# # Deferring the last step of the RWKV chunk-triangle inversion and its DRAM round trip until after the stick-breaking value projections

A Trainium2 kernel in Tile, reviewed for correctness before it was run.

## The reference

~~~python
import jax, jax.numpy as jnp
from jax import lax
import numpy as np
import math
D_MODEL = 1024
BATCH = 1
SEQ = 256
DEPTH = 1
CHUNK = 64
Q_BLOCK = 128
SB_HEADS = 8
SB_HEAD_DIM = 64
SB_WIDTH = SB_HEADS * SB_HEAD_DIM
RW_HEADS = 8
RW_HEAD_DIM = 64
RW_WIDTH = RW_HEADS * RW_HEAD_DIM
W_LORA = 64
A_LORA = 64
G_LORA = 128
GN_EPS = RW_HEAD_DIM * 1e-5
N_BRANCH = 2
SB_COLS = 3 * SB_WIDTH
RW_COLS = 3 * RW_WIDTH + W_LORA + A_LORA + G_LORA
GATE_COLS = N_BRANCH * D_MODEL
IN_COLS = SB_COLS + RW_COLS + GATE_COLS
D_FF = ((8 * D_MODEL + 3 * 256 - 1) // (3 * 256)) * 256
RMS_EPS = 1e-6
def rms_norm(x, g):
    xf = x.astype(jnp.float32)
    y = xf * lax.rsqrt(jnp.mean(xf * xf, axis=-1, keepdims=True) + RMS_EPS)
    return (y * g).astype(x.dtype)
def token_shift(p):
    return jnp.pad(p, ((0, 0), (1, 0), (0, 0)))[:, :-1]
def stick_breaking_attention(q, k, v):
    B, S, H, Dh = q.shape
    scale = Dh ** -0.5
    outs = []
    for i in range(S // Q_BLOCK):
        q0 = i * Q_BLOCK
        kv_len = q0 + Q_BLOCK
        qb = q[:, q0:kv_len]
        kb = k[:, :kv_len]
        vb = v[:, :kv_len]
        z = jnp.einsum('bqhd,bkhd->bhqk', qb, kb).astype(jnp.float32) * scale
        t_idx = q0 + jnp.arange(Q_BLOCK)[:, None]
        s_idx = jnp.arange(kv_len)[None, :]
        strict = s_idx < t_idx
        log_fail = jnp.where(strict, jax.nn.log_sigmoid(-z), 0.0)
        after = lax.cumsum(log_fail, axis=3, reverse=True) - log_fail
        w = jnp.where(strict, jnp.exp(jax.nn.log_sigmoid(z) + after), 0.0)
        outs.append(jnp.einsum('bhqk,bkhd->bqhd', w.astype(vb.dtype), vb))
    return jnp.concatenate(outs, axis=1)
def wkv7_scan(r, decay, k, v, kk, a):
    B, S, H, N = r.shape
    def to_chunks(t):
        return t.astype(jnp.float32).transpose(1, 0, 2, 3).reshape(S // CHUNK, CHUNK, B, H, N)
    def step(state, inp):
        r_t, w_t, k_t, v_t, kk_t, a_t = inp
        sa = jnp.einsum('bhvk,bhk->bhv', state, -kk_t)
        state = (state * w_t[:, :, None, :]
                 + sa[..., None] * (kk_t * a_t)[:, :, None, :]
                 + v_t[..., None] * k_t[:, :, None, :])
        return state, jnp.einsum('bhvk,bhk->bhv', state, r_t)
    def chunk_step(state, chunk_inp):
        return lax.scan(step, state, chunk_inp)
    state0 = jnp.zeros((B, H, N, N), jnp.float32)
    _, y = lax.scan(chunk_step, state0, tuple(to_chunks(t) for t in (r, decay, k, v, kk, a)))
    return y.reshape(S, B, H, N).transpose(1, 0, 2, 3)
def rwkv7_time_mix(p, mu, w0, w_up, a0, a_up, g_up, k_k, k_a, r_k, lnx_w, lnx_b):
    B, S, _ = p.shape
    H, N = RW_HEADS, RW_HEAD_DIM
    p = p + (token_shift(p) - p) * mu
    o1, o2, o3 = RW_WIDTH, 2 * RW_WIDTH, 3 * RW_WIDTH
    r, k, v = p[..., :o1], p[..., o1:o2], p[..., o2:o3]
    xw = p[..., o3:o3 + W_LORA]
    xa = p[..., o3 + W_LORA:o3 + W_LORA + A_LORA]
    xg = p[..., o3 + W_LORA + A_LORA:]
    w_raw = (w0 + jnp.tanh(xw) @ w_up).astype(jnp.float32)
    decay = jnp.exp(-jnp.exp(-jax.nn.softplus(-w_raw) - 0.5))
    a = jax.nn.sigmoid((a0 + xa @ a_up).astype(jnp.float32))
    g = jax.nn.sigmoid(xg) @ g_up
    kk = (k * k_k).astype(jnp.float32).reshape(B, S, H, N)
    kk = kk / jnp.maximum(jnp.linalg.norm(kk, axis=-1, keepdims=True), 1e-12)
    k = k.astype(jnp.float32) * (1.0 + (a - 1.0) * k_a)
    heads = lambda t: t.astype(jnp.float32).reshape(B, S, H, N)
    r_h, k_h, v_h = heads(r), heads(k), heads(v)
    y = wkv7_scan(r_h, heads(decay), k_h, v_h, kk, heads(a))
    mean = jnp.mean(y, axis=-1, keepdims=True)
    var = jnp.mean(jnp.square(y - mean), axis=-1, keepdims=True)
    y = ((y - mean) * lax.rsqrt(var + GN_EPS)).reshape(B, S, RW_WIDTH) * lnx_w + lnx_b
    bonus = (jnp.sum(r_h * k_h * r_k, axis=-1, keepdims=True) * v_h).reshape(B, S, RW_WIDTH)
    return ((y + bonus) * g).astype(p.dtype)
def first_inputs(seed: int = 0) -> dict:
    key = jax.random.key(seed)
    ks = jax.random.split(key, 24)
    L, D = DEPTH, D_MODEL
    nrm = lambda k_, shape, s: jax.random.normal(k_, shape, jnp.float32) * s
    return {
        "x": nrm(ks[0], (BATCH, SEQ, D), 1.0),
        "norm_mix_pre": 1.0 + nrm(ks[1], (L, D), 0.1),
        "w_in": nrm(ks[2], (L, D, IN_COLS), D ** -0.5),
        "b_gate": nrm(ks[3], (L, GATE_COLS), 0.1),
        "mu_rw": jax.random.uniform(ks[4], (L, RW_COLS), jnp.float32),
        "w0": jax.random.uniform(ks[5], (L, RW_WIDTH), jnp.float32, -6.0, 0.0),
        "w_up": nrm(ks[6], (L, W_LORA, RW_WIDTH), 0.1),
        "a0": nrm(ks[7], (L, RW_WIDTH), 0.1),
        "a_up": nrm(ks[8], (L, A_LORA, RW_WIDTH), 0.5 * A_LORA ** -0.5),
        "g_up": nrm(ks[9], (L, G_LORA, RW_WIDTH), G_LORA ** -0.5),
        "k_k": 0.85 + nrm(ks[10], (L, RW_WIDTH), 0.05),
        "k_a": 1.0 + nrm(ks[11], (L, RW_WIDTH), 0.05),
        "r_k": nrm(ks[12], (L, RW_HEADS, RW_HEAD_DIM), 0.1),
        "lnx_w": 1.0 + nrm(ks[13], (L, RW_WIDTH), 0.1),
        "lnx_b": nrm(ks[14], (L, RW_WIDTH), 0.02),
        "w_sb_out": nrm(ks[15], (L, SB_WIDTH, D), SB_WIDTH ** -0.5),
        "w_rw_out": nrm(ks[16], (L, RW_WIDTH, D), RW_WIDTH ** -0.5),
        "w_o": nrm(ks[17], (L, D, D), D ** -0.5),
        "norm_mix_post": 1.0 + nrm(ks[18], (L, D), 0.1),
        "norm_ffn_pre": 1.0 + nrm(ks[19], (L, D), 0.1),
        "w_ffn_gate": nrm(ks[20], (L, D, D_FF), D ** -0.5),
        "w_ffn_up": nrm(ks[21], (L, D, D_FF), D ** -0.5),
        "w_ffn_down": nrm(ks[22], (L, D_FF, D), D_FF ** -0.5),
        "norm_ffn_post": 1.0 + nrm(ks[23], (L, D), 0.1),
    }
def first_block(x, norm_mix_pre, w_in, b_gate, mu_rw, w0, w_up, a0, a_up, g_up, k_k, k_a, r_k,
              lnx_w, lnx_b, w_sb_out, w_rw_out, w_o, norm_mix_post, norm_ffn_pre,
              w_ffn_gate, w_ffn_up, w_ffn_down, norm_ffn_post):
    B, S, D = x.shape
    for l in range(DEPTH):
        h = rms_norm(x, norm_mix_pre[l])
        proj = h @ w_in[l]
        p_sb = proj[..., :SB_COLS]
        p_rw = proj[..., SB_COLS:SB_COLS + RW_COLS]
        gates = jax.nn.sigmoid(proj[..., SB_COLS + RW_COLS:] + b_gate[l])
        q = p_sb[..., :SB_WIDTH].reshape(B, S, SB_HEADS, SB_HEAD_DIM)
        k = p_sb[..., SB_WIDTH:2 * SB_WIDTH].reshape(B, S, SB_HEADS, SB_HEAD_DIM)
        v = p_sb[..., 2 * SB_WIDTH:].reshape(B, S, SB_HEADS, SB_HEAD_DIM)
        o_sb = stick_breaking_attention(q, k, v).reshape(B, S, SB_WIDTH)
        o_rw = rwkv7_time_mix(p_rw, mu_rw[l], w0[l], w_up[l], a0[l], a_up[l], g_up[l],
                              k_k[l], k_a[l], r_k[l], lnx_w[l], lnx_b[l])
        merged = (gates[..., :D] * (o_sb @ w_sb_out[l])
                  + gates[..., D:] * (o_rw @ w_rw_out[l]))
        x = x + rms_norm(merged @ w_o[l], norm_mix_post[l])
        h = rms_norm(x, norm_ffn_pre[l])
        f = (jax.nn.silu(h @ w_ffn_gate[l]) * (h @ w_ffn_up[l])) @ w_ffn_down[l]
        x = x + rms_norm(f, norm_ffn_post[l])
    return x
MEM_LEN = 256
ATT_WIDTH = D_MODEL // 2
HEAD_DIM = 64
N_ATT_HEADS = ATT_WIDTH // HEAD_DIM
CONV_WIDTH = D_MODEL - ATT_WIDTH
CONV_K = 3
DILATED_PATTERNS = ((128, 1), (512, 4), (2048, 16))
N_MEM_HEADS = 4
MEM_HEAD_DIM = D_MODEL // N_MEM_HEADS
D_FF_2 = 4 * D_MODEL
NORM_EPS = 1e-6
NEG_INF = -1e30
IN_COLS_2 = 3 * ATT_WIDTH + 3 * CONV_WIDTH
def rms_norm_2(x, g):
    xf = x.astype(jnp.float32)
    y = xf * lax.rsqrt(jnp.mean(xf * xf, axis=-1, keepdims=True) + NORM_EPS)
    return (y * g.astype(jnp.float32)).astype(x.dtype)
def dilated_window_attention(q, k, v, window, dilation):
    b, s, h, e = q.shape
    steps = window // dilation
    span = steps * dilation
    s_pad = -(-s // span) * span
    nb = s_pad // span
    pad = ((0, 0), (0, s_pad - s), (0, 0), (0, 0))
    def blocks(t):
        return jnp.pad(t, pad).reshape(b, nb, steps, dilation, h, e)
    def with_prev(t):
        prev = jnp.pad(t, ((0, 0), (1, 0), (0, 0), (0, 0), (0, 0), (0, 0)))[:, :-1]
        return jnp.concatenate([prev, t], axis=2)
    qb = blocks(q)
    kk = with_prev(blocks(k))
    vv = with_prev(blocks(v))
    scale = 1.0 / math.sqrt(e)
    scores = jnp.einsum('bnqrhe,bnkrhe->bnrhqk', qb, kk).astype(jnp.float32) * scale
    i = jnp.arange(steps)[:, None]
    j = jnp.arange(2 * steps)[None, :]
    band = (j >= i) & (j <= i + steps)
    has_prev = (jnp.arange(nb) > 0)[:, None, None]
    valid = band[None] & (has_prev | (j[None] >= steps))
    scores = jnp.where(valid[None, :, None, None], scores, NEG_INF)
    lse = jax.nn.logsumexp(scores, axis=-1)
    p = jnp.exp(scores - lse[..., None]).astype(v.dtype)
    o = jnp.einsum('bnrhqk,bnkrhe->bnqrhe', p, vv)
    o = o.reshape(b, s_pad, h, e)[:, :s]
    lse = jnp.transpose(lse, (0, 1, 4, 2, 3)).reshape(b, s_pad, h)[:, :s]
    return o, lse
def short_gated_conv(bg, cg, xc, conv_w):
    u = cg * xc
    up = jnp.pad(u, ((0, 0), (CONV_K - 1, 0), (0, 0)))
    s = u.shape[1]
    conv = sum(up[:, tap:tap + s] * conv_w[tap] for tap in range(CONV_K))
    return bg * conv
def hybrid_mixer(h, w_in, conv_w, g_attn_out, g_conv_out, w_out):
    b, s, _ = h.shape
    proj = h @ w_in
    q, k, v, bg, cg, xc = jnp.split(proj, 6, axis=-1)
    q = q.reshape(b, s, N_ATT_HEADS, HEAD_DIM)
    k = k.reshape(b, s, N_ATT_HEADS, HEAD_DIM)
    v = v.reshape(b, s, N_ATT_HEADS, HEAD_DIM)
    outs, lses = [], []
    for window, dilation in DILATED_PATTERNS:
        o, lse = dilated_window_attention(q, k, v, window, dilation)
        outs.append(o)
        lses.append(lse)
    mix_w = jax.nn.softmax(jnp.stack(lses, axis=0), axis=0)
    attn = jnp.einsum('pbsh,pbshe->bshe', mix_w, jnp.stack(outs, axis=0).astype(jnp.float32))
    attn = attn.astype(h.dtype).reshape(b, s, ATT_WIDTH)
    conv = short_gated_conv(bg, cg, xc, conv_w)
    merged = jnp.concatenate([rms_norm_2(attn, g_attn_out), rms_norm_2(conv, g_conv_out)], axis=-1)
    return merged @ w_out
def memory_cross_attention(h, mem_n, w_q_mem, w_kv_mem, w_o_mem):
    b, s, _ = h.shape
    q = (h @ w_q_mem).reshape(b, s, N_MEM_HEADS, MEM_HEAD_DIM)
    kv = mem_n @ w_kv_mem
    k, v = jnp.split(kv, 2, axis=-1)
    k = k.reshape(b, MEM_LEN, N_MEM_HEADS, MEM_HEAD_DIM)
    v = v.reshape(b, MEM_LEN, N_MEM_HEADS, MEM_HEAD_DIM)
    scores = jnp.einsum('bshe,bmhe->bhsm', q, k).astype(jnp.float32) / math.sqrt(MEM_HEAD_DIM)
    p = jax.nn.softmax(scores, axis=-1).astype(v.dtype)
    o = jnp.einsum('bhsm,bmhe->bshe', p, v).reshape(b, s, D_MODEL)
    return o @ w_o_mem
def squared_relu_mlp(h, w_up, w_down):
    a = jax.nn.relu(h @ w_up)
    return (a * a) @ w_down
def second_inputs(seed: int = 0) -> dict:
    key = jax.random.key(seed)
    ks = jax.random.split(key, 17)
    f32 = jnp.float32
    def dense(k, fan_in, shape, gain=1.0):
        return jax.random.normal(k, shape, f32) * (gain * fan_in ** -0.5)
    def gain(k, n):
        return 1.0 + 0.02 * jax.random.normal(k, (n,), f32)
    return {
        "x": jax.random.normal(ks[0], (BATCH, SEQ, D_MODEL), f32),
        "mem": jax.random.normal(ks[1], (BATCH, MEM_LEN, D_MODEL), f32),
        "g_mix": gain(ks[2], D_MODEL),
        "w_in": dense(ks[3], D_MODEL, (D_MODEL, IN_COLS_2)),
        "conv_w": dense(ks[4], CONV_K, (CONV_K, CONV_WIDTH)),
        "g_attn_out": gain(ks[5], ATT_WIDTH),
        "g_conv_out": gain(ks[6], CONV_WIDTH),
        "w_out": dense(ks[7], D_MODEL, (D_MODEL, D_MODEL), 0.5),
        "g_xattn": gain(ks[8], D_MODEL),
        "g_mem": gain(ks[9], D_MODEL),
        "w_q_mem": dense(ks[10], D_MODEL, (D_MODEL, D_MODEL)),
        "w_kv_mem": dense(ks[11], D_MODEL, (D_MODEL, 2 * D_MODEL)),
        "w_o_mem": dense(ks[12], D_MODEL, (D_MODEL, D_MODEL), 0.5),
        "g_mlp": gain(ks[13], D_MODEL),
        "w_up": dense(ks[14], D_MODEL, (D_MODEL, D_FF_2)),
        "w_down": dense(ks[15], D_FF_2, (D_FF_2, D_MODEL), 0.5),
        "g_final": gain(ks[16], D_MODEL),
    }
def second_block(x, mem, g_mix, w_in, conv_w, g_attn_out, g_conv_out, w_out,
              g_xattn, g_mem, w_q_mem, w_kv_mem, w_o_mem,
              g_mlp, w_up, w_down, g_final):
    for _ in range(DEPTH):
        x = x + hybrid_mixer(rms_norm_2(x, g_mix), w_in, conv_w, g_attn_out, g_conv_out, w_out)
        x = x + memory_cross_attention(rms_norm_2(x, g_xattn), rms_norm_2(mem, g_mem),
                                       w_q_mem, w_kv_mem, w_o_mem)
        x = x + squared_relu_mlp(rms_norm_2(x, g_mlp), w_up, w_down)
    return rms_norm_2(x, g_final)
def setup_inputs(seed=0):
    out = dict(first_inputs(seed))
    for name, value in second_inputs(seed + 1).items():
        if name != "x":
            out[name + "_2"] = value
    return out
def reference(
    x, norm_mix_pre, w_in, b_gate, mu_rw, w0, w_up, a0, a_up, g_up, k_k, k_a, r_k, lnx_w, lnx_b,
    w_sb_out, w_rw_out, w_o, norm_mix_post, norm_ffn_pre, w_ffn_gate, w_ffn_up, w_ffn_down,
    norm_ffn_post, mem_2, g_mix_2, w_in_2, conv_w_2, g_attn_out_2, g_conv_out_2, w_out_2,
    g_xattn_2, g_mem_2, w_q_mem_2, w_kv_mem_2, w_o_mem_2, g_mlp_2, w_up_2, w_down_2, g_final_2,
):
    x = first_block(
        x, norm_mix_pre, w_in, b_gate, mu_rw, w0, w_up, a0, a_up, g_up, k_k, k_a, r_k, lnx_w,
        lnx_b, w_sb_out, w_rw_out, w_o, norm_mix_post, norm_ffn_pre, w_ffn_gate, w_ffn_up,
        w_ffn_down, norm_ffn_post,
    )
    return second_block(
        x, mem_2, g_mix_2, w_in_2, conv_w_2, g_attn_out_2, g_conv_out_2, w_out_2, g_xattn_2,
        g_mem_2, w_q_mem_2, w_kv_mem_2, w_o_mem_2, g_mlp_2, w_up_2, w_down_2, g_final_2,
    )
_drawn_inputs = setup_inputs
def setup_inputs(seed=0):
    import zlib
    import numpy as np
    out = dict(_drawn_inputs(seed))
    spreads = {}
    factors = {'lnx_b': 4.558,
     'g_mix_2': 6.088,
     'g_attn_out_2': 8.0,
     'g_conv_out_2': 8.0,
     'g_xattn_2': 8.0,
     'g_mem_2': 8.0,
     'g_mlp_2': 7.439,
     'g_final_2': 2.725}
    for name, (base, spread) in spreads.items():
        noise = np.random.default_rng([zlib.crc32(name.encode()), seed]).standard_normal(out[name].shape)
        drawn = base * np.exp(spread * noise) if base else spread * noise
        out[name] = __import__('jax').numpy.asarray(drawn.astype(out[name].dtype))
    for name, factor in factors.items():
        out[name] = (out[name] * factor).astype(out[name].dtype)
    return out
~~~

## The kernel before

This version passed the check below.

Parts that the change does not touch are left out, as marked.

~~~python
import math
from contextlib import ExitStack
import concourse.bass as bass
import concourse.tile as tile
from concourse import mybir
from concourse._compat import with_exitstack
F32 = mybir.dt.float32
F32R = mybir.dt.float32r
BF16 = mybir.dt.bfloat16
AF = mybir.ActivationFunctionType
ALU = mybir.AluOpType
AX = mybir.AxisListType
PSUM = bass.MemoryType.PSUM
DRAM = bass.MemoryType.DRAM
P = 128
T = 256
D = 1024
KC = D // P
KS = 4
FFN_FIRST = [("w_ffn_gate", 0), ("w_ffn_up", 0), ("w_ffn_gate", 1), ("w_ffn_up", 1)]
SW = KS * 256
AHEAD = 3
HD = 64
NH = 8
NP = NH // 2
CH = 64
FF = 2816
NEG = -1e30
EPS = 1e-6
PHASE = 192
GN_EPS = HD * 1e-5
VECS = [
# ... lines 33 to 37 left out
VOFF = {}
# ... lines 39 to 42 left out
NVEC = _o
CONSTS = [
# ... lines 45 to 48 left out
COFF = {}
# ... lines 50 to 53 left out
NCST = _o
NRES = COFF["eyeT"][0]
WEIGHTS = {
# ... lines 57 to 61 left out
}
def slabs(rows, cols, width=256):
    out, off, per = [], 0, SW // width
    for c in range(0, cols, width):
        for k in range(0, rows // P, per):
            m = min(per, rows // P - k)
            out.append((off, k, m, c))
            off += P * m * width
# ... lines 70 to 74 left out
class Net:
    def __init__(self, ctx, tc, io):
# ... lines 77 to 82 left out
        pool = lambda name, bufs=1, **k: ctx.enter_context(tc.tile_pool(name=name, bufs=bufs, **k))
        self.keep = pool("keep")
        self.cst = self.keep.tile([P, NRES], F32, name="cst")
        self.vec = self.keep.tile([P, NVEC], F32, name="vec")
        self.small = self.keep.tile([P, 8], F32, name="small")
        self.ones = self.keep.tile([P, P], F32, name="ones")
        self.pr = pool("wraw", 3)
        self.ph = pool("whi", 4)
        self.pl = pool("wlo", 4)
        acts = pool("acts")
        self.shift(acts, PHASE)
        self.xh = acts.tile([P, KC, T], F32R, name="xh")
        self.xl = acts.tile([P, KC, T], F32R, name="xl")
        self.zh = acts.tile([P, NP, T], F32R, name="zh")
        self.zl = acts.tile([P, NP, T], F32R, name="zl")
    def shift(self, pool, bytes_):
        t = pool.tile([P, bytes_ // 4], F32, name="shift")
        self.nc.gpsimd.memset(t[:, 0:1], 0.0)
    def psum(self, ctx, **bufs):
        for k, b in bufs.items():
            p = ctx.enter_context(self.tc.tile_pool(name=f"{k}{b}", bufs=b, space=PSUM, reuse_waits="tile"))
# ... lines 104 to 107 left out
    def load_c(self, pool, name):
        o, w = COFF[name]
        t = pool.tile([P, w], F32, name=name)
# ... lines 111 to 115 left out
    def _chain(self, ins):
        if self.last_table is not None:
            self.tc.add_manual_dep(
# ... lines 119 to 144 left out
    def slab(self, name, i):
# ... lines 146 to 148 left out
        raw = self.pr.tile([P, SW], F32, tag="wraw", name="wraw")
        hi = self.ph.tile([P, SW], F32R, tag="whi", name="whi")
        lo = self.pl.tile([P, SW], F32R, tag="wlo", name="wlo")
        nc.sync.dma_start(raw[:, :w], self.io[name][off:off + P * w].rearrange("(p n) -> p n", p=P))
        nc.scalar.copy(hi[:, :w], raw[:, :w])
        nc.vector.tensor_sub(lo[:, :w], raw[:, :w], hi[:, :w].bitcast(F32))
# ... lines 155 to 162 left out
    def together(self, groups, xh, xl, between=None):
        banks = [self.bank() for _ in groups]
        for b in range(blocks(groups[0][0])):
            if b == 1 and between is not None:
                between()
            for ps, (name, g) in zip(banks, groups):
                self.block(ps, name, g, b, xh, xl, False)
        return banks
    def tokens(self, name, g, xh, xl):
        banks = [self.bank().rearrange("p c t -> p (c t)") for _ in range(2)]
        per, count = blocks(name), WEIGHTS[name][0] // P
        for b in range(per):
            hi, lo, k0, m = self.next_slab(name, g * per + b)
            for t, ps in enumerate(banks):
                tt = slice(t * P, (t + 1) * P)
                for k in range(m):
                    kk = k0 + k
# ... lines 180 to 190 left out
    def bank(self):
        return self.pmm.tile([P, 2, T], F32, tag="mm", name="mm")
    def block(self, ps, name, g, b, xh, xl, tok):
# ... lines 194 to 198 left out
        for c in range(cols):
            cc = slice(c * P, (c + 1) * P)
            for k in range(m):
                for t, (w, a) in enumerate(((hi, xh), (hi, xl), (lo, xh))):
# ... lines 203 to 210 left out
    def ax(self, name):
        return self.pax.tile([P, 512], F32, tag="ax", name=name)
    def sx(self, name):
        return self.psx.tile([P, 512], F32, tag="sx", name=name)
    def zz(self, name):
        return self.pzz.tile([P, 2, 512], F32, tag="zz", name=name)
# ... lines 217 to 223 left out
    def sumsq(self, pool, s, acc):
        sq = pool.tile([P, 2, T], F32, tag="t2", name="sq", bufs=self.t2)
# ... lines 226 to 228 left out
        a2 = pool.tile([P, 2, T], F32, tag="t2", name="sqa", bufs=self.t2)
# ... lines 230 to 234 left out
    def rstd_sum(self, pool, parts, width, tag, square=None, turned=False):
# ... lines 236 to 240 left out
        lg = pool.tile([P, T], F32, tag="t1", name="lg", bufs=1)
        r = pool.tile([P, T], F32, tag=tag, name=tag)
        self.act(lg, ps[:, :T], AF.Ln, bias=self.eps, scale=1.0 / width)
        self.act(r, lg, AF.Exp, scale=-0.5)
        if square is not None:
            self.act(square, lg, AF.Exp, scale=-1.0)
        return r
    def rstd_tok(self, pool, parts, width, square=None, out=None):
        pr = self.ax("rtok")
        for i, p in enumerate(parts):
            for t in range(2):
                self.mm(pr[:, t:t + 1], p[:, t * P:(t + 1) * P], self.ones[:, 0:1],
                        start=i == 0 and t == 0)
        rt = pool.tile([P, 2], F32, name="rt") if out is None else out
        self.act(rt, pr[:, 0:2], AF.Ln, bias=self.eps, scale=1.0 / width)
        if square is not None:
            self.act(square, rt, AF.Exp, scale=-1.0)
        self.act(rt, rt, AF.Exp, scale=-0.5)
        return rt
# ... lines 260 to 277 left out
    def normed(self, pool, src, r, gname, hi, lo):
        for i, s in enumerate(src):
            h = pool.tile([P, 2, T], F32, tag="t2", name="nh", bufs=self.t2)
# ... lines 281 to 284 left out
def staggered(count, *stages, apart=1):
    n = len(stages)
    for s in range(count + n - 1):
        for k, stage in zip(range(n - 1, -1, -1), stages):
            if 0 <= s - k < count:
                stage(s - k)
# ... lines 291 to 297 left out
def network(ctx, tc, io, out):
# ... lines 299 to 326 left out
    tmp = ctx.enter_context(tc.tile_pool(name="tmp", bufs=1, reuse_waits="tile"))
    n.psum(ctx, mm=4, ax=4)
    res = ctx.enter_context(tc.tile_pool(name="res", bufs=1, reuse_waits="tile"))
    n.x = res.tile([P, KC, T], F32, name="x")
    nc.scalar.dma_start(n.x.rearrange("p c t -> p (c t)"), io["x"])
    with ExitStack() as mid:
        mem = mid.enter_context(tc.tile_pool(name="mem", bufs=1, reuse_waits="tile"))
        kT = [mem.tile([P, KC, T], F32R, name=f"kT{i}") for i in range(2)]
        vm = [mem.tile([P, 2, D], F32R, name=f"vm{i}") for i in range(2)]
        with tc.tile_pool(name="wide", bufs=1, reuse_waits="tile") as wide:
# ... lines 337 to 346 left out
def first(n):
    nc, tc = n.nc, n.tc
    with ExitStack() as ctx:
        tmp = ctx.enter_context(tc.tile_pool(name="tmp1", bufs=1))
# ... lines 351 to 353 left out
        one = ctx.enter_context(tc.tile_pool(name="one", bufs=1))
        n.shift(one, 608)
        s4 = ctx.enter_context(tc.tile_pool(name="s4", bufs=14))
        dr = ctx.enter_context(tc.tile_pool(name="dr", bufs=1, space=DRAM))
        n.shift(ctx.enter_context(tc.tile_pool(name="gap", bufs=1)), 640)
        def S(name, *shape):
            return s4.tile([P, *(shape or (NP, T))], F32, tag="s4", name=name)
        def B(name, *shape):
            return b4.tile([P, *(shape or (NP, T))], F32, tag="b4", name=name)
        xin = [S("x0"), S("x1")]
        for i in range(2):
            nc.sync.dma_start(xin[i].rearrange("p c t -> p (c t)"), n.io["x"][:, i * 1024:(i + 1) * 1024])
            n.fetch(1)
        nc.scalar.dma_start(n.vec, n.io["vec"])
# ... lines 368 to 370 left out
        xg = start.enter_context(tc.tile_pool(name="xg", bufs=1))
        gh = xg.tile([P, KC, T], F32R, name="gh")
        gl = xg.tile([P, KC, T], F32R, name="gl")
# ... lines 374 to 381 left out
        omu = one.tile([P, 14], F32, name="omu")
        o = VOFF["mu_rw"]
        nc.vector.tensor_scalar(omu, n.vec[:, o:o + 14], -1.0, 1.0, op0=ALU.mult, op1=ALU.add)
        oka = one.tile([P, NP], F32, name="oka")
        o = VOFF["k_a"]
        nc.vector.tensor_scalar(oka, n.vec[:, o:o + NP], -1.0, 1.0, op0=ALU.mult, op1=ALU.add)
        pad = [one.tile([P, 2, 272], F32, tag="pad", name=f"pad{i}", bufs=2) for i in range(2)]
# ... lines 389 to 393 left out
        def shifted(g, dst, d0, scale=None, swapped=False):
# ... lines 395 to 398 left out
            t = pad[g % 2]
            out = dst[:, d0:d0 + 2, :]
            y = tmp.tile([P, 2, T], F32, tag="c2", name="y", bufs=3) if swapped else out
            for c in range(2):
# ... lines 403 to 416 left out
        shifted(0, xs, 0, r)
        nc.sync.dma_start(n.cst, n.io["cst"][:, :NRES])
        nc.sync.dma_start(lora, n.io["lora"])
        nc.sync.dma_start(gup, n.io["g_up"])
        nc.sync.dma_start(w0b, n.io["w0"].rearrange("(o f) -> o f", o=1).to_broadcast([P, 512]))
        kf = S("k")
        shifted(1, kf, 0, r)
# ... lines 424 to 426 left out
        b4 = ctx.enter_context(tc.tile_pool(name="b4", bufs=8))
# ... lines 428 to 430 left out
        for h in range(2):
            ps = n.ax("wraw")
            n.mm(ps, xs[0:64, 0, h * P:(h + 1) * P], lora[0:64, :])
            wr = tmp.tile([P, 512], F32, tag="c2", name="wr", bufs=3)
# ... lines 435 to 454 left out
        EP = s4.tile([P, 4 * NP, CH + 1], F32, tag="rv", name="EP", bufs=3)
        nc.vector.memset(EP[:, :, 0:1], 1.0)
        EN = S("EN")
# ... lines 458 to 472 left out
        pend = one.tile([P, NP, 4], F32, name="pend")
# ... lines 474 to 477 left out
        for i in range(2):
            ps = n.ax("kss")
            ksq = tmp.tile([P, 2, T], F32, tag="c2", name="ksq", bufs=3)
            nc.scalar.activation(ksq, kk[:, 2 * i:2 * i + 2, :], AF.Square)
            n.mm(ps, n.c("blk"), ksq)
            cl = tmp.tile([P, 2, T], F32, tag="c2", name="cl", bufs=3)
# ... lines 484 to 487 left out
        AR = [S(f"AR{h}", NP, 2, P) for h in range(2)]
# ... lines 489 to 501 left out
        KB = [S(f"KB{h}", NP, 2, 2, CH) for h in range(2)]
        RX = [S(f"R{h}", NP, 2, P) for h in range(2)]
        BK = [S(f"BK{h}", NP, 2, P) for h in range(2)]
# ... lines 505 to 520 left out
        rT, vT = (s4.tile([P, NP, T], F32, tag="rv", name=k, bufs=3) for k in "rv")
# ... lines 522 to 549 left out
                                           op0=ALU.add, op1=ALU.mult)
            nc.scalar.activation(gT[:, j, :], gT[:, j, :], AF.Copy, scale=n.v("lnx_w", j))
        park = dr.tile([2, P, NP * T], F32, name="park")
        flat = lambda t: t.rearrange("p j c -> p (j c)")
        nc.sync.dma_start(park[0], flat(gT))
        nc.sync.dma_start(park[1], flat(gb))
        MG = [[S(f"MG{h}{q}", NP, 2, P) for q in range(2)] for h in range(2)]
        Y0 = S("Y0")
        scrM = dr.tile([2, NH, 4, 32, 32], F32, name="scrM")
        both = lambda c: n.c(c).rearrange("p (o x) -> p o x", o=1).to_broadcast([P, 2, 2 * P])
        for h in range(2):
            for q in range(2):
                pn = [n.ax("mgnh") for _ in range(2)]
                for i in range(2):
                    for c in range(2):
                        cc = slice(64 * c, 64 * c + 64)
                        for r_ in range(2):
                            rr = slice(64 * r_, 64 * r_ + 64)
                            o = pn[r_][:, i * T:(i + 1) * T].rearrange("p (a s) -> p a s", a=2)[:, :, cc]
                            n.mm(o, KB[h][rr, 2 * q + i, c].rearrange("p k s -> p (k s)"),
                                 AR[h][rr, 2 * q + i, :, cc], start=i == 0 and c == 0)
                nh = []
                for r_ in range(2):
                    ps = pn[r_].rearrange("p (i x) -> p i x", i=2)
                    nc.vector.tensor_mul(MG[h][q][:, r_:NP:2].rearrange("p i a s -> p i (a s)"), ps,
                                         both("wmask"))
                    nh.append(tmp.tile([P, 2, 2, P], F32, tag="c2", name="nhm", bufs=3))
                    nc.vector.tensor_mul(nh[r_].rearrange("p i a s -> p i (a s)"), ps, both("kmask"))
                for b in range(4):
                    bb = slice(32 * b, 32 * b + 32)
                    nc.sync.dma_start(scrM[h, 4 * q:4 * q + 4, b].rearrange("u i t -> i u t"),
                                      MG[h][q][bb, :, 0, bb])
                psn = [n.sx("nv") for _ in range(2)]
                halves = [(i, r_, slice(64 * r_, 64 * r_ + 64)) for i in range(2) for r_ in range(2)]
                for i, r_, rr in halves:
                    n.mm(psn[i][:, rr], nh[r_][:, i, 0, :], Vt[:, h, 2 * q + i, rr], start=r_ == 0)
                for i, r_, rr in halves:
                    n.mm(psn[i][rr, P:2 * P], Vt[:, h, 2 * q + i, rr], nh[r_][:, i, 1, :], start=False)
                for i in range(2):
                    j = 2 * q + i
                    nc.scalar.copy(RX[h][:, j, 1, :], psn[i][:, 0:P])
                    nc.scalar.copy(Y0[:, j, h * P:(h + 1) * P], psn[i][:, P:2 * P])
        qs, ks, vs_ = B("qs"), B("ks"), B("vs", 2, 512)
        for g in range(2):
            ps = n.group("w_sb", g, n.xh, n.xl)
            nc.scalar.activation(qs[:, 2 * g:2 * g + 2, :], ps, AF.Copy, scale=HD ** -0.5)
        for g in range(2):
            ps = n.group("w_sb", 2 + g, n.xh, n.xl)
            nc.scalar.copy(ks[:, 2 * g:2 * g + 2, :], ps)
        def sb_v(g):
            ps = n.group("w_sb", 4 + g, n.xh, n.xl, tok=True)
            nc.vector.tensor_copy(vs_[:, :, g * 256:(g + 1) * 256], ps)
        Q = s4.tile([P, 2, 528], F32, tag="rv", name="Q", bufs=3)
        qf = Q.rearrange("p g x -> p (g x)")
        for e in range(2):
            nc.sync.dma_start(qf[64 * e:64 * e + 64, :1024], scrM.rearrange("h u b i t -> (h u b) (i t)"))
        nc.vector.memset(qf[:, 0:1024:33], 1.0)
        diag = Q[:, :, :512].rearrange("p g (i t) -> p g i t", t=32)
        TF = one.tile([P, 2, 272], F32, tag="pad", name="TF", bufs=2)
        aux = one.tile([P, 2, 272], F32, tag="pad", name="aux", bufs=2)
        tf = TF.rearrange("p g x -> p (g x)")
        nc.gpsimd.memset(tf, 0.0)
        for e in range(2):
            for g in range(2):
                o = 272 * g + 8 * e
                nc.gpsimd.memset(tf[64 * e:64 * e + 64, o:o + 33 * 7 + 1:33], 1.0)
        tri = TF[:, :, :256].rearrange("p g (r t) -> p g r t", t=32)
        for t in range(1, 16):
            pr = tmp.tile([P, 2, 8, 16], F32, tag="c2", name="pr", bufs=3)
            q = diag[:, :, 0:t + 1, t:t + 1].rearrange("p g i o -> p g o i").to_broadcast([P, 2, 8, t + 1])
            nc.vector.tensor_mul(pr[:, :, :, :t + 1], tri[:, :, :, :t + 1], q)
            nc.vector.tensor_reduce(tri[:, :, :, t:t + 1], pr[:, :, :, :t + 1], axis=AX.X, op=ALU.add)
        scrX = dr.tile([64, 2, 128], F32, name="scrX")
        own, wq = (aux[:, g, :128].rearrange("p (r t) -> p r t", t=16) for g in range(2))
        nc.scalar.copy(own, tri[:, 1, :, :16])
        low16 = S("low16", 16, 16)
        for e in range(2):
            nc.sync.dma_start(scrX[:, e, :], own[64 * e:64 * e + 64].rearrange("p r t -> p (r t)"))
        for e in range(2):
            nc.sync.dma_start(low16[64 * e:64 * e + 64].rearrange("p i t -> p (i t)"),
                              scrX.rearrange("x e y -> x (e y)"))
        full = tf[:, :512].rearrange("p (g r t) -> p g r t", g=2, t=32)
        square = qf[:, :512].rearrange("p (i t) -> p i t", t=32)[:, :, 16:]
        def rows(dst, left, right):
            for r in (0, 4):
                pr = S("prw", 4, 16, 16)
                nc.vector.tensor_mul(
                    pr, left[:, r:r + 4, :].rearrange("p r (o i) -> p r o i", o=1).to_broadcast([P, 4, 16, 16]),
                    right.rearrange("p (o i) t -> p o t i", o=1).to_broadcast([P, 4, 16, 16]))
                nc.vector.tensor_reduce(dst[:, r:r + 4, :].rearrange("p r (t o) -> p r t o", o=1), pr,
                                        axis=AX.X, op=ALU.add)
        rows(wq, full[:, 0, :, :16], square)
        rows(full[:, 0, :, 16:], wq, low16)
        scrT = dr.tile([2, NH, 4, 32, 32], F32, name="scrT")
        sT = scrT.rearrange("h u b (g e r) t -> e (h u b) g (r t)", g=2, e=2)
        for e in range(2):
            nc.sync.dma_start(sT[e], tf[64 * e:64 * e + 64, :512].rearrange("p (g x) -> p g x", g=2))
        TT = [S(f"TT{h}", NH, P) for h in range(2)]
        low = n.c("low32").rearrange("p (o c) -> p o c", o=1).to_broadcast([P, NP, P])
        for h in range(2):
            nc.gpsimd.memset(TT[h], 0.0)
            for b in range(4):
                bb = slice(32 * b, 32 * b + 32)
                nc.sync.dma_start(TT[h][bb, :, bb], scrT[h, :, b, :, :].rearrange("u i t -> i u t"))
            for q in range(2):
                nc.vector.tensor_mul(MG[h][q][:, :, 0, :], MG[h][q][:, :, 0, :], low)
        sbf = tmp.tile([P, 384], F32, tag="t30", name="sbf", bufs=4)
        o, w = COFF["sbmask"]
        nc.scalar.dma_start(sbf, n.io["cst"][:, o:o + w])
        sbm = one.tile([P, 384], BF16, name="sbm")
        nc.scalar.copy(sbm, sbf)
        idb = one.tile([P, P], BF16, name="idb")
        nc.scalar.copy(idb, n.c("ident"))
        sh = b4.tile([P, NP, T], F32R, tag="b4", name="sh")
        sl = b4.tile([P, NP, T], F32R, tag="b4", name="sl")
        pz, zm = {}, {}
        half = [slice(64 * r_, 64 * r_ + 64) for r_ in range(2)]
        def sb_scores(j):
            p = pz[j] = n.zz("pz")
            for o, kc, qc in ((slice(0, T), slice(0, P), slice(0, T)), (slice(T, T + P), slice(P, T), slice(P, T))):
                for r_, rr in enumerate(half):
                    n.mm(p[:, r_, o], ks[rr, j, kc], qs[rr, j, qc], start=kc.start == 0)
            for r_ in range(2):
                n.mm(p[:, r_, :384], idb, sbm, start=False)
            z = tmp.tile([P, 2, 384], F32, tag="t30", name="zm", bufs=4)
            ab = tmp.tile([P, 2, 384], F32, tag="t30", name="ab", bufs=4)
            nc.scalar.activation(ab, p[:, :, :384], AF.Abs)
            n.act(ab, ab, AF.Exp, scale=-1.0)
            n.act(ab, ab, AF.Ln, bias=n.one)
            nc.vector.scalar_tensor_tensor(z, p[:, :, :384], 0.0, ab, op0=ALU.max, op1=ALU.add)
            zm[j] = z, ab
        def sb_weights(j):
            p, (z, ab) = pz[j], zm[j]
            for r_ in range(2):
                n.mm(p[:, r_, :384], n.c("suffix"), z[:, r_, :], start=False)
            for r_ in range(2):
                n.mm(p[:, r_, P:T], n.c("negones"), z[:, r_, T:384], start=False)
            n.act(ab, p[:, :, :384], AF.Exp)
        def sb_values(j):
            wt = zm[j][1]
            po = n.sx("po")
            for t, o, wc in ((0, slice(0, T), slice(0, T)), (1, slice(P, T), slice(T, 384))):
                for r_, rr in enumerate(half):
                    i = 2 * j + r_
                    n.mm(po[rr, o], vs_[:, t, 64 * i:64 * i + 64], wt[:, r_, wc], start=t == 0)
            of = tmp.tile([P, T], F32, tag="c2", name="of", bufs=3)
            nc.vector.tensor_copy(of, po[:, :T])
            n.split(of, sh[:, j, :], sl[:, j, :])
        early.close()
        n.psum(sb, zz=2, sx=2)
        n.weave(staggered(NP, sb_values, sb_weights, sb_scores, apart=2))
        sb_v(0)
        sb_v(1)
        gr = [B(f"gate{i}") for i in range(4)]
        def gate(g, final):
            i, h = g // 2, 2 * (g % 2)
            ps = n.group("w_gate", g, n.xh, n.xl)
            if final:
                sig(g, ps)
            else:
                nc.scalar.copy(gr[i][:, h:h + 2, :], ps)
        def sig(g, src=None):
            i, h = g // 2, 2 * (g % 2)
            for c in range(2):
                o = gr[i][:, h + c, :]
                n.act(o, o if src is None else src[:, c, :], AF.Sigmoid, bias=n.v("b_gate", 2 * g + c))
        for g in range(4):
            gate(g, False)
        n.unweave()
        sb.close()
        n.psum(late, ax=6)
        n.table("sigmoid_and_others")
        for g in range(4):
            sig(g)
        SA = [s4.tile([P, 2, NP, P], F32, tag="rv", name=f"SA{i}", bufs=3) for i in range(3)]
        Sd = [SA[i][:, 0] for i in range(3)]
        Ac = [SA[i][:, 1] for i in range(2)]
        for i in range(3):
            nc.gpsimd.memset(SA[i][:, :2 if i < 2 else 1], 0.0)
        def solve(h):
            X, px, xs, ys = RX[h], {}, {}, {}
            for q in range(2):
                px[q] = n.ax("px")
                for i in range(4):
                    u = 4 * q + i
                    n.mm(px[q][:, i * P:(i + 1) * P].rearrange("p (a s) -> p a s", a=2),
                         TT[h][:, u, :], X[:, u // 2, :, 64 * (u % 2):64 * (u % 2) + 64],
                         start=i == 0)
                xs[q] = tmp.tile([P, 4, P], F32, tag="c2", name="x0", bufs=3)
                (nc.vector.tensor_copy if q else nc.scalar.copy)(
                    xs[q].rearrange("p i s -> p (i s)"), px[q])
            yield
            for q in range(2):
                py = n.ax("py")
                for i in range(4):
                    n.mm(py[:, i * P:(i + 1) * P], MG[h][q][:, i, 0, :], xs[q][:, i, :], start=i == 0)
                ys[q] = tmp.tile([P, 4, P], F32, tag="t30", name="y1", bufs=4)
                (nc.vector.tensor_copy if q else nc.scalar.copy)(
                    ys[q].rearrange("p i s -> p (i s)"), py)
            yield
            for q in range(2):
                for i in range(4):
                    n.mm(px[q][:, i * P:(i + 1) * P], TT[h][:, 4 * q + i, :], ys[q][:, i, :], start=False)
                src = px[q].rearrange("p (j r a s) -> p j r a s", j=2, r=2, a=2)
                for i in range(2):
                    for r_ in range(2):
                        (nc.scalar.copy if r_ else nc.vector.tensor_copy)(
                            X[:, 2 * q + i, :, 64 * r_:64 * r_ + 64], src[:, i, r_])
            yield
            pg = n.ax("pg")
            py = n.ax("pgu")
            for j in range(NP):
                for a, ps in enumerate((pg, py)):
                    for r_, rr in enumerate(half):
                        n.mm(ps[rr, j * P:(j + 1) * P], X[:, j, a, rr],
                             MG[h][j // 2][:, 2 * (j % 2) + r_, 1, :], start=j == 0)
            hh = slice(h * P, (h + 1) * P)
            nc.vector.tensor_sub(AR[h][:, :, 1, :], AR[h][:, :, 1, :],
                                 pg.rearrange("p (j s) -> p j s", j=NP))
            nc.vector.tensor_add(Y0[:, :, hh], py.rearrange("p (j s) -> p j s", j=NP), Y0[:, :, hh])
        e64 = n.c("eye64").rearrange("p (o s) -> p o s", o=1).to_broadcast([P, NP, CH])
        def state(c, prev):
            h, cc = c // 2, slice(CH * (c % 2), CH * (c % 2) + CH)
            oc = slice(CH - CH * (c % 2), P - CH * (c % 2))
            X = RX[h]
            pb, pk = n.ax("pb"), n.ax("pk")
            if prev is not None:
                pa = n.ax("pa")
            for j in range(NP):
                jj = slice(j * P, (j + 1) * P)
                n.mm(pk[:, jj], BK[h][oc, j, 1, :], Vt[oc, h, j, :], start=j == 0)
                n.mm(pb[:, jj], BK[h][cc, j, 0, :], X[cc, j, 1, :], start=j == 0)
                if prev is not None:
                    n.mm(pa[:, jj], X[cc, j, 0, :], BK[h][cc, j, 0, :], start=j == 0)
            if prev is not None:
                for r_, rr in enumerate(half):
                    nc.vector.tensor_sub(
# ... lines 787 to 796 left out
        def outputs(h):
            cs = [c for c in (2 * h, 2 * h + 1) if c > 0]
            ps = n.ax("ys")
            w = len(cs) * CH
            tt = slice(cs[0] * CH, (h + 1) * P)
            for j in range(NP):
                for i, c in enumerate(cs):
# ... lines 804 to 834 left out
        def normalized():
            n.table("natural_log_exp_and_others")
            yc, gw, gb = S("yc"), S("gw"), S("gb")
            nc.sync.dma_start(flat(gw), park[0])
            nc.sync.dma_start(flat(gb), park[1])
            oh, ol = norm["o"] = [s4.tile([P, NP, T], F32R, tag="s4", name=k) for k in ("oh", "ol")]
            pv = {}
            for i in range(2):
                ii = slice(2 * i, 2 * i + 2)
                ps = n.ax("mean")
                n.mm(ps, n.c("blk"), Y0[:, ii, :])
# ... lines 846 to 848 left out
                sq = tmp.tile([P, 2, T], F32, tag="c2", name="ysq", bufs=3)
# ... lines 850 to 852 left out
            for i in range(2):
                ii = slice(2 * i, 2 * i + 2)
                yi = yc[:, ii, :]
                ps = n.ax("var")
                n.mm(ps, n.c("blk"), pv[i])
                lv = tmp.tile([P, 2, T], F32, tag="t30", name="lgv", bufs=4)
# ... lines 859 to 876 left out
        for g in range(4):
            ps = n.group("w_rw_out", g, oh, ol)
            gg = slice(2 * (g % 2), 2 * (g % 2) + 2)
            t = tmp.tile([P, 2, T], F32, tag="t2", name="mt", bufs=n.t2)
            nc.vector.tensor_mul(t, ps, gr[2 + g // 2][:, gg, :])
# ... lines 882 to 884 left out
def branch_add(n, tmp, pool, w, hi, lo, gname, filler, after, side=False):
    nc = n.nc
    f = pool.tile([P, KC, T], F32, tag="f", name="f")
# ... lines 888 to 898 left out
    filler()
    for i, (a, b) in enumerate(zip(pairs(f), pairs(n.x))):
        nc.vector.tensor_mul(a, a, r)
        nc.vector.tensor_add(b, b, a)
# ... lines 903 to 906 left out
def ffn(n, tmp, wide, filler):
    nc, tc = n.nc, n.tc
    with tc.tile_pool(name="ffn", bufs=1, reuse_waits="tile") as pool:
# ... lines 910 to 914 left out
        fh = pool.tile([P, FF // P, T], F32R, name="fh")
        fl = pool.tile([P, FF // P, T], F32R, name="fl")
        for g in range(FF // 256):
            pg = banks[2 * g] if g < 2 else n.group("w_ffn_gate", g, n.xh, n.xl)
            s = tmp.tile([P, 2, T], F32, tag="t2", name="s", bufs=n.t2)
# ... lines 920 to 922 left out
            m = tmp.tile([P, 2, T], F32, tag="t2", name="m", bufs=n.t2)
# ... lines 924 to 928 left out
def memory(n, mem, wide, tmp, kT, vm):
    nc = n.nc
    m = wide.tile([P, KC, T], F32, tag="f", name="mraw")
    nc.scalar.dma_start(m.rearrange("p c t -> p (c t)"), n.io["mem"])
    mh = mem.tile([P, KC, T], F32R, name="memh")
    ml = mem.tile([P, KC, T], F32R, name="meml")
# ... lines 935 to 938 left out
    def kv(g, ps=None):
        ps = n.group("w_kv_mem_2", g, mh, ml, tok=g >= 4, ps=ps)
        if g < 4:
            k = tmp.tile([P, 2, T], F32, tag="t2", name="k", bufs=n.t2)
            nc.vector.tensor_mul(k, ps, r)
            n.split(k, kT[0][:, 2 * g:2 * g + 2, :], kT[1][:, 2 * g:2 * g + 2, :])
        else:
            cc = slice((g - 4) * 256, (g - 3) * 256)
            for t in range(2):
                nc.scalar.activation(vm[0][:, t, cc], ps[:, t, :], AF.Copy, scale=rt[:, t:t + 1])
# ... lines 949 to 951 left out
def hybrid(n, tmp, kv):
    nc, tc = n.nc, n.tc
    with ExitStack() as ctx:
        pool = ctx.enter_context(tc.tile_pool(name="hyb", bufs=1, reuse_waits="tile"))
        yh = pool.tile([P, KC, T], F32R, name="yh")
        yl = pool.tile([P, KC, T], F32R, name="yl")
        r2 = pool.tile([P, T], F32, name="r2")
# ... lines 959 to 965 left out
        q = pool.tile([P, NP, T], F32, name="q2")
        k = pool.tile([P, NP, T], F32, name="k2")
        v = pool.tile([P, 2, 512], F32, name="v2")
# ... lines 969 to 973 left out
        at = pool.tile([P, NP, T], F32, name="at")
        dil = n.load_c(pool, "dil").rearrange("p (h s) -> p h s", h=2)
        ws, wts = {}, {}
        half = [slice(64 * r_, 64 * r_ + 64) for r_ in range(2)]
        def scores(j):
            pz = [n.ax("pz") for _ in range(2)]
            for o, qc, kc in ((slice(0, P), slice(0, P), slice(0, P)), (slice(P, P + T), slice(P, T), slice(0, T))):
                for r_, rr in enumerate(half):
                    n.mm(pz[r_][:, o], q[rr, j, qc], k[rr, j, kc], start=o.start == 0)
            w = ws[j] = pool.tile([P, 2, 384], F32, tag="t30", name="w", bufs=3)
            st = pool.tile([P, 2, 8], F32, tag="st2", name="st2", bufs=2)
            parts = [(r_, h, slice(P * h, P + T * h)) for r_ in range(2) for h in range(2)]
            for r_, h, cols in parts:
                wc, sc = w[:, r_, cols], st[:, r_, :]
# ... lines 988 to 994 left out
        def turned(j):
            wt = wts[j] = pool.tile([P, 2, 384], F32, tag="t30", name="wt2", bufs=3)
# ... lines 997 to 1001 left out
        def values(j):
            wt = wts[j]
            po = n.bank().rearrange("p c t -> p (c t)")
            for t, o, wc in ((0, slice(0, T), slice(0, T)), (1, slice(P, T), slice(T, 384))):
                for r_, rr in enumerate(half):
                    i = 2 * j + r_
# ... lines 1008 to 1020 left out
        bg = pool.tile([P, NP, T], F32, name="bg")
        cg = pool.tile([P, NP, T], F32, name="cg")
        u = pool.tile([P, NP, T + 2], F32, name="u")
        cv = pool.tile([P, NP, T], F32, name="cv")
# ... lines 1025 to 1031 left out
        for g in range(2):
            gg = slice(2 * g, 2 * g + 2)
            ps = n.group("w_in_2", 10 + g, n.xh, n.xl)
            nc.vector.tensor_mul(u[:, gg, 2:], ps, cg[:, gg, :])
# ... lines 1036 to 1048 left out
def cross(n, tmp, kT, vm, kv):
    nc, tc = n.nc, n.tc
    with ExitStack() as ctx:
        pool = ctx.enter_context(tc.tile_pool(name="xat", bufs=1, reuse_waits="tile"))
        oh = pool.tile([P, KC, T], F32R, name="xoh")
        ol = pool.tile([P, KC, T], F32R, name="xol")
# ... lines 1055 to 1059 left out
        rn = pool.tile([P, 2], F32, name="rn")
        nc.vector.tensor_scalar(rn, rt, -1.0, None, op0=ALU.mult)
        qh, ql, ws, wts = {}, {}, {}, {}
        for h in range(4):
            qh[h] = pool.tile([P, 2, T], F32R, tag="qh", name="qh", bufs=4)
            ql[h] = pool.tile([P, 2, T], F32R, tag="ql", name="ql", bufs=4)
# ... lines 1066 to 1071 left out
        def scores(h):
            pz = n.ax("pz")
            for t in range(2):
                tt = slice(t * P, (t + 1) * P)
                for i, (o, a, b) in enumerate(three(pz[:, t * T:(t + 1) * T], [
                        (qh[h][:, c, tt], ql[h][:, c, tt], kT[0][:, 2 * h + c, :], kT[1][:, 2 * h + c, :])
                        for c in range(2)])):
                    n.mm(o, a, b, start=t == 0 and i == 0)
            st = pool.tile([P, 8], F32, tag="st", name="st", bufs=4)
            w = ws[h] = tmp.tile([P, 2, T], F32, tag="t2", name="w", bufs=n.t2)
# ... lines 1082 to 1092 left out
        def turned(h):
# ... lines 1094 to 1098 left out
            wts[h] = [pool.tile([P, 2, T], F32R, tag=f"xw{i}", name=f"xw{i}", bufs=2) for i in range(2)]
# ... lines 1100 to 1102 left out
        def values(h):
            po = n.ax("po")
            for c in range(2):
                cc = slice(h * 256 + c * P, h * 256 + (c + 1) * P)
                for i, (o, a, b) in enumerate(three(po[:, c * T:(c + 1) * T], [
                        (vm[0][:, s, cc], vm[1][:, s, cc], wts[h][0][:, s, :], wts[h][1][:, s, :])
                        for s in range(2)])):
                    n.mm(o, a, b, start=c == 0 and i == 0)
            po = po.rearrange("p (c t) -> p c t", c=2)
            hh = slice(2 * h, 2 * h + 2)
            nc.scalar.copy(oh[:, hh, :], po)
            nc.vector.tensor_sub(ol[:, hh, :], po, oh[:, hh, :].bitcast(F32))
# ... lines 1115 to 1126 left out
def mlp(n, tmp, out):
    nc, tc = n.nc, n.tc
    with ExitStack() as ctx:
        pool = ctx.enter_context(tc.tile_pool(name="mlp", bufs=1, reuse_waits="tile"))
        n.shift(pool, 512)
        ah = pool.tile([P, 32, T], F32R, name="ah")
        al = pool.tile([P, 32, T], F32R, name="al")
        n.scaled(pairs(n.x), "g_mlp_2", n.xh, n.xl)
        gf = pool.tile([P, D], F32, name="gf")
        r2 = pool.tile([P, 2], F32, name="r2")
        xt = pool.tile([P, 2, D], F32, name="xt")
        def norm():
            n.rstd_tok(pool, [n.squares(tmp, pairs(n.x))], D, square=r2)
        def turned():
            for f in range(2):
# ... lines 1142 to 1157 left out
        for g in range(16):
            ps = banks[g] if g < 4 else n.group("w_up_2", g, n.xh, n.xl)
            a = tmp.tile([P, 2, T], F32, tag="t2", name="a", bufs=n.t2)
            nc.scalar.activation(a, ps, AF.Relu)
            m = tmp.tile([P, 2, T], F32, tag="t2", name="m", bufs=n.t2)
# ... lines 1163 to 1165 left out
        o = pool.tile([P, 2, D], F32, name="o")
        st = pool.tile([P, 2, 4], F32, name="fst")
        for g in range(2):
            gg = slice(g * 512, (g + 1) * 512)
            for t, ps in enumerate(n.tokens("w_down_2", g, ah, al)):
                y = xt[:, t, gg]
                nc.vector.scalar_tensor_tensor(y, ps, r2[:, t:t + 1], y, op0=ALU.mult, op1=ALU.add)
                sq = tmp.tile([P, 512], F32, tag="t2", name="sq", bufs=n.t2)
                nc.scalar.activation(sq, y, AF.Square, accum_out=st[:, t, g:g + 1])
                nc.vector.tensor_mul(o[:, t, gg], y, gf[:, gg])
        for t in range(2):
# ... lines 1177 to 1180 left out
            for f in range(2):
# ... lines 1182 to 1184 left out
                else:
                    nc.scalar.activation(oo, oo, AF.Copy, scale=s[:, 3:4])
                nc.sync.dma_start(out[t * P:(t + 1) * P, f * 512:(f + 1) * 512], oo)
def constants():
    import numpy as np
# ... lines 1190 to 1199 left out
    c["suffix"] = np.where(i[:, None] >= i[None, :], f(-1), f(0))
    c["negones"] = np.full((P, P), -1, f)
    tri = np.where(i[:, None] < i[None, :], f(0), f(NEG))
    c["sbmask"] = np.concatenate([tri, np.zeros((P, P), f), tri], 1)
# ... lines 1204 to 1209 left out
    c["eye64"] = np.tile(np.eye(64, dtype=f), (2, 1))
# ... lines 1211 to 1216 left out
def arrays_of(inputs):
# ... lines 1218 to 1223 left out
    mu = g["mu_rw"].reshape(-1)
    lo = slice(1536, 1792)
    order = lambda t: np.concatenate([t[..., lo], t[..., 512:1024], t[..., 0:512], t[..., 1024:1536]], -1)
    vecs = dict(g)
# ... lines 1228 to 1248 left out
def kernel(**inputs):
# ... lines 1250 to 1254 left out
    for name, a in arrays_of(inputs).items():
        arrays[f"in_{name}"] = a
        io[name] = nc.dram_tensor(f"in_{name}", a.shape, mybir.dt.from_np(a.dtype), kind="ExternalInput").ap()
    out = nc.dram_tensor("out_0", (T, D), F32, kind="ExternalOutput").ap()
# ... lines 1259 to 1263 left out
~~~

## The change

The second `rows` product of the 32x32 triangle inverse, the store to `scrT` and the eight block loads into `TT` move into a function `inverted()`, which is called after the value projections of the stick-breaking attention. The vector engine and the sync queue can then serve the start of attention first, since `TT` is not needed until `solve`. The zero fill of `TT` and the masking of `MG` stay early. The four product scratch tiles are now created once and handed to `rows` in pairs.

~~~diff
--- before.py
+++ after.py
@@ -629,31 +629,33 @@
             nc.sync.dma_start(low16[64 * e:64 * e + 64].rearrange("p i t -> p (i t)"),
                               scrX.rearrange("x e y -> x (e y)"))
         full = tf[:, :512].rearrange("p (g r t) -> p g r t", g=2, t=32)
         square = qf[:, :512].rearrange("p (i t) -> p i t", t=32)[:, :, 16:]
-        def rows(dst, left, right):
-            for r in (0, 4):
-                pr = S("prw", 4, 16, 16)
+        def rows(dst, left, right, prods):
+            for r, pr in zip((0, 4), prods):
                 nc.vector.tensor_mul(
                     pr, left[:, r:r + 4, :].rearrange("p r (o i) -> p r o i", o=1).to_broadcast([P, 4, 16, 16]),
                     right.rearrange("p (o i) t -> p o t i", o=1).to_broadcast([P, 4, 16, 16]))
                 nc.vector.tensor_reduce(dst[:, r:r + 4, :].rearrange("p r (t o) -> p r t o", o=1), pr,
                                         axis=AX.X, op=ALU.add)
-        rows(wq, full[:, 0, :, :16], square)
-        rows(full[:, 0, :, 16:], wq, low16)
+        prods = [S("prw", 4, 16, 16) for _ in range(4)]
+        rows(wq, full[:, 0, :, :16], square, prods[:2])
         scrT = dr.tile([2, NH, 4, 32, 32], F32, name="scrT")
         sT = scrT.rearrange("h u b (g e r) t -> e (h u b) g (r t)", g=2, e=2)
-        for e in range(2):
-            nc.sync.dma_start(sT[e], tf[64 * e:64 * e + 64, :512].rearrange("p (g x) -> p g x", g=2))
         TT = [S(f"TT{h}", NH, P) for h in range(2)]
         low = n.c("low32").rearrange("p (o c) -> p o c", o=1).to_broadcast([P, NP, P])
         for h in range(2):
             nc.gpsimd.memset(TT[h], 0.0)
-            for b in range(4):
-                bb = slice(32 * b, 32 * b + 32)
-                nc.sync.dma_start(TT[h][bb, :, bb], scrT[h, :, b, :, :].rearrange("u i t -> i u t"))
             for q in range(2):
                 nc.vector.tensor_mul(MG[h][q][:, :, 0, :], MG[h][q][:, :, 0, :], low)
+        def inverted():
+            rows(full[:, 0, :, 16:], wq, low16, prods[2:])
+            for e in range(2):
+                nc.sync.dma_start(sT[e], tf[64 * e:64 * e + 64, :512].rearrange("p (g x) -> p g x", g=2))
+            for h in range(2):
+                for b in range(4):
+                    bb = slice(32 * b, 32 * b + 32)
+                    nc.sync.dma_start(TT[h][bb, :, bb], scrT[h, :, b, :, :].rearrange("u i t -> i u t"))
         sbf = tmp.tile([P, 384], F32, tag="t30", name="sbf", bufs=4)
         o, w = COFF["sbmask"]
         nc.scalar.dma_start(sbf, n.io["cst"][:, o:o + w])
         sbm = one.tile([P, 384], BF16, name="sbm")
@@ -699,8 +701,9 @@
         n.psum(sb, zz=2, sx=2)
         n.weave(staggered(NP, sb_values, sb_weights, sb_scores, apart=2))
         sb_v(0)
         sb_v(1)
+        inverted()
         gr = [B(f"gate{i}") for i in range(4)]
         def gate(g, final):
             i, h = g // 2, 2 * (g % 2)
             ps = n.group("w_gate", g, n.xh, n.xl)
~~~

## The check

The check is the build for the chip, then a run in the instruction-level simulator with its race detector on. The run must end, and the outputs must be finite and agree with the reference within bounds. The ways it can end:

A. it passes
B. a data race: two accesses to the same memory (SBUF, PSUM or DRAM) that nothing orders, a PSUM bank conflict among them
C. a semaphore race: a wait that different increments can meet, or an increment or clear that is not ordered with a wait and can change what the wait sees
D. deadlock or hang: instructions wait on each other for ever, whether the build finds the cycle, the simulator stops, or the run times out
E. NaN or inf turns up in an output or on the way
F. wrong values: finite, but they differ from the reference by more than the check allows
G. a read of memory that was never written or still holds another tile's data, or an access out of bounds
H. the build refuses the kernel: no space, an operand or instruction that the hardware rules do not allow, or a check of the builder such as low-precision accumulation
I. the chip stops the program with an error

## The review, before the run

**Slots of tag `s4` (the main risk).** `S` allocates every tile under `tag="s4"` from `tile_pool(name="s4", bufs=14)`, so there are 14 slots. A slot is taken at a tile's first write, and the tiles of one tag are first written in code order. The `prods` list reserves nothing when it is created.

The new order of first writes is `low16`, `prods[0]`, `prods[1]`, `TT0`, `TT1`, and then `prods[2]` and `prods[3]` inside `inverted()`.

These `s4` tiles are held when `inverted()` writes `prods[2]`:
- `AR` has 2. `solve` reads and updates `AR[h][:, :, 1, :]`.
- `RX` has 2. They are `X` in `solve` and `state`.
- `BK` has 2. `state` reads them.
- `MG` has 4. `solve` reads planes 0 and 1 of each.
- `Y0` has 1. `solve` adds into it and `normalized` reads it.
- `TT` has 2. They are filled by `nc.gpsimd.memset(TT[h], 0.0)` and read by `solve`.
- `low16` has 1. Its reader is `rows(full[:, 0, :, 16:], wq, low16, prods[2:])`.

That makes 2+2+2+4+1+2+1 = 14, so every slot is occupied. `KB0` and `KB1` were released after the masked-product loop. `prods[0]` and `prods[1]` were released after the first `rows`, but `TT0` and `TT1` take that space. Any further `s4` tile hidden in the omitted lines could only make the count worse.

`prods[2]` is the fifteenth tile. The releases it could wait for are these:
- `low16` is released after the second `rows`, whose first instruction is the multiply that writes `prods[2]`. That is a cycle.
- `TT`, `MG`, `RX`, `AR`, `BK` and `Y0` are released after `solve`, `state` and later work. `solve` multiplies by `TT`, and its loads read `scrT`. `scrT` is stored from `tf`, which the same second `rows` must finish first. That is a cycle too.

No slot can become free. The scheduler cannot let `prods[2]` go ahead of the `TT` memsets, because first writes of one tag keep code order.

**The version before.** It had 11 long-lived tiles plus `low16`, which is 12, and so at least two slots for `prw`. Both `rows` calls ended before `TT` was first written, so `prw` and `low16` could all be released. Postponing only the second `rows` extends `low16` past the `TT` fill and breaks this budget.

**Other places checked.**
- `TF` and `aux` (tag `pad`, 2 slots) now live longer. No later `pad` allocation is visible, so this is safe.
- `Q` (tag `rv`, 3 slots) is last read by the first `rows`, through `square`, which stays early. The `SA` tiles are not held up.
- The visible `b4` tiles (`qs`, `ks`, `vs`, `sh`, `sl`, gates) are not touched by the change.
- `scrT` and `TT` keep their tracked order: `rows` writes `tf`, `sT[e]` is stored, then the loads fill `TT[h][bb, :, bb]` after the memset. `solve` comes later in the code.
- `wq` is written by the first `rows` and not overwritten before the second. Shapes and operands of both products are unchanged.
- The `MG` masking still follows the `scrM` stores, which read the unmasked blocks. Tile orders that write after the read.
- The PSUM pools are untouched. The change has no matmul, so banks and accumulation are as before.
- Semaphores are all generated, and the change adds no manual wait.
- Numerics are the same operations in the same dependency order, so values would match if it ran.

The least trusted place is the first multiply of the second `rows` call in `inverted()`, where `prods[2]` needs a slot. A slot deadlock is found when the kernel is built, so the simulator would not be reached.

Chances: A 4%, B 0.5%, C 0.5%, D 92%, E 0.5%, F 0.5%, G 1%, H 1%, I 0%.

Forecast: D.

## The result

The version deadlocked.

~~~text
DeadlockException: Deadlock detected!
Tile TT1_1326 (needed by I-1330, InstMemset from kernel.py::647) is waiting for a slot of tag 's4' of pool 's4' (bufs=14); all of that tag's slots are held by AR0_486, AR1_487, BK0_504, BK1_505, MG00_860, MG01_861, MG10_862, MG11_863, R0_502, R1_503, TT0_1325, Vt_822, Y0_864, low16_1311.
Tile whi_2580 (needed by I-2583, InstTensorCopy from kernel.py::153) is waiting for a slot of tag 'whi' (without tag= or offset=, a tile's tag is its name) of pool 'whi' (bufs=4); all of that tag's slots are held by whi_2437, whi_2469, whi_2508, whi_2544.
Tile wraw_2764 (needed by I-2767, InstDMACopy from kernel.py::152) is waiting for a slot of tag 'wraw' (without tag= or offset=, a tile's tag is its name) of pool 'wraw' (bufs=3); all of that tag's slots are held by wraw_2579, wraw_2615, wraw_2734.
If the tiles on a line above must be live at the same time, raise bufs= for their tag or give some of them another tag.
  line 1262, in kernel: with tile.TileContext(nc) as tc:
~~~

## Why

**What the code asks for.** Tag `s4` has 14 slots (`bufs=14`). A tile takes its slot at its first write, and tiles of one tag are first written in code order.

In the changed code that order is:
1. `low16`.
2. `prods[0]` and `prods[1]`, in the first `rows`.
3. `TT0`, then `TT1`, in `nc.gpsimd.memset(TT[h], 0.0)`.
4. `prods[2]` and `prods[3]`, inside `inverted()`.

**The count.** The message lists the holders: AR 2, BK 2, MG 4, R 2, `Vt`, `Y0`, `low16` and `TT0`, which makes 14. Twelve of these (AR, BK, MG, R, `Vt`, `Y0`) are needed by `solve`, `state` or later code. With `low16` the total is 13, so one slot is left. `prods[0]`, `prods[1]` and `TT0` use that slot in turn. The memset of trip h = 1 (line 647, `TT1_1326`) then finds none.

**The cycle.**
- In code order, `low16` is filled first, the waiter `TT1` comes next, and the last reader of `low16` comes after it: `rows(full[:, 0, :, 16:], wq, low16, prods[2:])`.
- `TT1` waits for a slot. `low16` cannot give one up until the second `rows` has multiplied by it.
- That multiply writes `prods[2]`, which is first written after `TT1` in the same tag and needs a slot itself.
- The other holders cannot help. `solve` multiplies by `TT`, whose loads read `scrT`, which is stored from `tf` after the second `rows`.

**Why the version before fitted.** It had the same 12 tiles plus `low16`, with one slot for each `prw` in turn. Both `rows` calls ended before `TT` was written. The slots of `low16` and of the last `prw` then went to `TT0` and `TT1`, exactly 14 again. The budget had no slack.

**The other two lines of the message.** Their tile numbers are higher than `TT1`'s, so those tiles were created later. `slab` creates `raw`, `hi`, `lo` in that order, so `whi_2580` is the copy of `wraw_2579`. `wraw_2764` waits for slots that include the one `wraw_2579` holds, and `whi_2580` waits for older `whi` slabs. This fits weight work backed up behind the stuck part. The message does not show which matmuls hold the older slabs.

**Repair (none is shown; this one is not run).** Keep the second `rows` deferred, and move the two memsets into `inverted()`, after `rows` and before the block loads:

~~~python
for h in range(2):
    nc.gpsimd.memset(TT[h], 0.0)
    for b in range(4):
        ...
~~~

`prods[2]` then takes the fourteenth slot, and `prods[3]` reuses it after the reduction. `low16` and `prods[3]` are freed before `TT0` and `TT1` are written. This restores the old order of first writes, so it removes the cycle and does not merely silence the check. No `s4` first write is visible between the two places.

Raising `bufs` by one would not be enough: `prods[2]` would need a sixteenth slot. Whether SBUF has room for 16 is not shown.

**Lines with no part in the fault.** Creating `prods` as a list takes no slot. The `MG` masking may stay early. The `scrT` store and the `TT` loads add no tile.

**Not settled.** The allocation of `Vt` is left out, so its tag is known only from the message. Whether the repaired version meets any later fault is also unknown.

## On a chip

Nothing reaches a chip: the exception is raised on leaving `tile.TileContext`, while the kernel is being built. The dependency is a true cycle under these slot counts and this order of first writes, and not a checker's caution. If it were emitted as waits, it would be the unsatisfiable set of dependencies that the Trainium skill's "Debugging Trainium Hangs" lists as a cause of hangs.

## The review in hindsight

The review was right. The deciding step was seeing that "Postponing only the second `rows` extends `low16` past the `TT` fill", together with tracing every other holder it had counted back to the second `rows` through `TT`, `scrT` and `tf`.

One real flaw is in the count. The review found 14 with both `TT` tiles inside and named `prods[2]` as the waiter. The message adds `Vt`, so the pool was already full at `TT0`, and `TT1` was the waiter. For the same reason, "so at least two slots for `prw`" in the earlier version is off by one: there was one. The claim that `TT0` and `TT1` take the space of `prods[0]` and `prods[1]` is also wrong, since those two shared one slot.

The tag of `Vt` stands in left-out lines, so the review could not have read it. Its use in `state`, after `solve`, was visible and marked it as a long-lived tile worth a doubt. The review did say that any hidden `s4` tile could only make the count worse, which is how it turned out.

The wait it named would still have been next in line: with 15 slots, `TT1` fits and `prods[2]` does not.

## What to carry to other kernels

When a change moves the last reader of a tile later, recount its tag at every first write that the reader now falls behind, including tiles merely zero-filled early. A tag that was exactly full at one of those first writes has no room there for one longer lifetime. If a waiting tile's slot can be freed only by an instruction that itself needs a later slot of the same tag, the build deadlocks. Move the early first write behind the deferred work, or count the extra slots in full.
